# A change to a kernel

A Trainium2 kernel in Tile for eight cores. Each change is traced through the code before it is run; then its result is given, and at the end why.

## The inputs

From the reference program:

~~~python
D_MODEL = 1024
BATCH = 1
SEQ = 512
DEPTH = 1
HEAD_DIM = 64
ATTN_HEADS = 8
DILATION_GROUPS = ((128, 1), (512, 4), (2048, 16))
N_GROUPS = len(DILATION_GROUPS)
ATTN_WIDTH = ATTN_HEADS * HEAD_DIM
QKV_WIDTH = N_GROUPS * ATTN_WIDTH
BLOCK = 128
ROPE_THETA = 10000.0
NEG_INF = -1e30
SSM_GROUP = 16
SSM_GROUPS = 32
SSM_WIDTH = SSM_GROUP * SSM_GROUPS
SSM_STATE = 64
DT_MIN = 1e-3
DT_MAX = 1e-1
N_BRANCH = 2
IN_WIDTH = 3 * QKV_WIDTH + SSM_WIDTH + N_BRANCH * D_MODEL
D_FF = -(-(8 * D_MODEL) // (3 * 256)) * 256
DN_ALPHA = (2.0 * DEPTH) ** 0.25
DN_BETA = (8.0 * DEPTH) ** -0.25
LN_EPS = 1e-5
kernel_name = "dilated_attn_s5_gated_hybrid_deepnorm"
~~~

## The kernel

This version passes the check below. Parts that the changes do not touch are left out, as marked.

~~~python
import math
import ml_dtypes
import numpy as np
import concourse.bass as bass
from concourse import mybir
BF = mybir.dt.bfloat16
F32 = mybir.dt.float32
ALU = mybir.AluOpType
ACT = mybir.ActivationFunctionType
AX = mybir.AxisListType
ALL8 = ("core_a", "core_b", "hbm")
GROUPS = [list(range(8))]
ALPHA = 2.0 ** 0.25
EPS = 1e-5
NEG = -1e30
def input_shard_spec():
    return {
        "ssm_a_re": (None, ALL8, None),
        "ssm_a_im": (None, ALL8, None),
        "ssm_log_dt": (None, ALL8),
        "ssm_b_re": (None, ALL8, None, None),
        "ssm_b_im": (None, ALL8, None, None),
# ... lines 23 to 30 left out
ORDERED = {mybir.EngineType.PE, mybir.EngineType.SP, mybir.EngineType.Pool, mybir.EngineType.Activation, mybir.EngineType.DVE}
def _constants():
# ... lines 33 to 44 left out
    jm = np.zeros((128, 128), np.float32)
# ... lines 46 to 57 left out
    c16 = np.concatenate(
        [eye, small, 0.125 * eye, 0.125 * rot, rot, np.cos(ang), np.sin(ang), m1, m2, jm, ones], axis=1
    ).astype(ml_dtypes.bfloat16)
    pair = 0.5 * (n[:, None] % 64 == n[None, :] % 64).astype(np.float32)
    return c16, pair
def kernel(tc, ins, outs):
    nc = tc.nc
    E = mybir.EngineType
    c16_np, pair_np = _constants()
    c16_d = nc.inline_tensor(c16_np, name="c16")
    pair_d = nc.inline_tensor(pair_np, name="pair")
    with tc.sbuf_pool(name="sb", bufs=1) as P:
        with tc.manual_schedule(engines=ORDERED):
            _body(tc, ins, outs, P, c16_d, pair_d, c16_np.shape[1])
def _body(tc, ins, outs, P, c16_d, pair_d, NC16):
    nc = tc.nc
    PS_ = tc.psum_pool(name="ps", bufs=1)
    PS = PS_.__enter__()
    out = outs[0]
    v, sc, gp, pe, sp = nc.vector, nc.scalar, nc.gpsimd, nc.tensor, nc.sync
    def bank(shape, dt=F32):
        return PS.tile(shape, dt, tag="b", bufs=4, name="bk")
    def wide(shape, dt=F32):
        return PS.tile(shape, dt, tag="s", bufs=2, name="wd")
    f = lambda shape, name, dt=F32: P.tile(shape, dt, name=name)
    pid = sp.partition_id()
    pidg = gp.partition_id()
    c16 = f([128, NC16], "c16s", BF)
    x = ins["x"][0].rearrange("(n r) d -> r n d", r=4)
    xn = P.tile([128, 4, 1024], BF, name="xn", tag="A")
    sp.dma_start(out=c16[:, 0:266], in_=c16_d[:, 0:266])
    ident = c16[:, 0:128]
# ... lines 90 to 94 left out
    jm, ones = c16[:, C0 + 1664 : C0 + 1792], c16[:, C0 + 1792 : C0 + 1920]
    ldt = f([128, 4], "ldt", BF)
    par = f([128, 2, 4], "par", BF)
    for t in range(4):
        sp.dma_start(out=xn[:, t, :], in_=x[t])
    sc.dma_start(out=ldt[:], in_=ins["ssm_log_dt"][0:1, :].broadcast_to([128, 4]))
    for i, nm in enumerate(("ssm_a_re", "ssm_a_im")):
        for h in range(2):
            sc.dma_start(out=par[h * 64 : h * 64 + 64, i, :], in_=ins[nm][0].rearrange("g p -> p g"))
    rows = f([34, 128], "rows", BF)
    bst = f([128, 2, 4, 16], "bst", BF)
    cn = f([64, 2, 2, 64], "cn", BF)
    dvb = f([64, 4], "dvb", BF)
    gp.dma_start(out=rows[32:34], in_=ins["b_gate"][0, 0].rearrange("(j p) -> j p", p=128))
    for i, nm in enumerate(("ln1_g", "ln1_b", "ln2_g", "ln2_b")):
        gp.dma_start(out=rows[i * 8 : i * 8 + 8], in_=ins[nm][0].rearrange("(k p) -> k p", p=128))
    for vv, nm in enumerate(("ssm_c_re", "ssm_c_im")):
        gp.dma_start(out=cn[:, vv], in_=ins[nm][0].rearrange("g h p -> (g h) p").unsqueeze(1).broadcast_to([64, 2, 64]))
    for s_ in range(4):
        gp.dma_start(out=dvb[s_ * 16 : s_ * 16 + 16], in_=ins["ssm_d"][0].rearrange("(g h) -> h g", h=16))
    w_in = ins["w_in"][0].rearrange("(k p) f -> p k f", p=128)
    win = f([128, 8, 896], "win", BF)
    wu, wv, wg = win[:, :, 576:640], win[:, :, 384:576], win[:, :, 640:896]
    col = lambda base, g: bass.ds(pid * 64 + base + g * 512, 64)
    sp.dma_start(out=wu, in_=w_in[:, :, bass.ds(pid * 64 + 4608, 64)])
    for g in range(2):
        sp.dma_start(out=win[:, :, g * 64 : g * 64 + 64], in_=w_in[:, :, col(0, g)])
# ... lines 122 to 124 left out
        sp.dma_start(out=bst[hs, 0], in_=ins[ra][0].rearrange("g p h -> p g h"))
        sp.dma_start(out=bst[hs, 1], in_=ins[rb][0].rearrange("g p h -> p g h"))
    for g in range(2):
        sp.dma_start(out=win[:, :, 128 + g * 64 : 192 + g * 64], in_=w_in[:, :, col(1536, g)])
    sp.dma_start(out=c16[:, 266:NC16], in_=c16_d[:, 266:NC16])
    sp.dma_start(out=win[:, :, 256:320], in_=w_in[:, :, col(0, 2)])
    sp.dma_start(out=win[:, :, 320:384], in_=w_in[:, :, col(1536, 2)])
    for g in range(3):
        sp.dma_start(out=wv[:, :, g * 64 : g * 64 + 64], in_=w_in[:, :, col(3072, g)])
    sp.dma_start(out=wg, in_=w_in[:, :, bass.ds(pid * 256 + 5120, 256)])
    wag = f([128, 8, 1024], "wag", BF)
    sp.dma_start(out=wag[0:64], in_=ins["w_attn_br"][0].rearrange("(R c) f -> c R f", c=64))
    sp.dma_start(out=wag[64:128], in_=ins["w_glu"][0].rearrange("(R c) f -> c R f", c=64))
    wss = f([128, 4, 1024], "wss", BF)
    sp.dma_start(out=wss[:], in_=ins["w_ssm_br"][0].rearrange("(k p) f -> p k f", p=128))
# ... lines 140 to 142 left out
        sp.dma_start(out=wo[:, i * 4 : i * 4 + 4], in_=wod[:, i * 4 : i * 4 + 4])
    wfg = f([128, 8, 352], "wfg", BF)
    wfu = f([128, 8, 352], "wfu", BF)
    sp.dma_start(out=wfg[:], in_=ins["w_ff_gate"][0].rearrange("(k p) f -> p k f", p=128))
    sp.dma_start(out=wfu[:], in_=ins["w_ff_up"][0].rearrange("(k p) f -> p k f", p=128))
    wdd = ins["w_ff_down"][0]
    gb2 = f([128, 2, 512], "gb2", BF)
    pair = f([128, 128], "pair")
    msk = P.tile([128, 4, 512], BF, name="msk", tag="F")
    msk4 = msk[:].rearrange("p r (s n) -> p r s n", s=4)
    gp.memset(msk[:], 0.0)
    gp.affine_select(out=msk4, in_=msk4, pattern=[[1, 4], [-1, 4], [-4, 128]], compare_op=ALU.is_ge, fill=NEG, base=0, channel_multiplier=4)
    gp.affine_select(out=msk4, in_=msk4, pattern=[[-1, 4], [1, 4], [4, 128]], compare_op=ALU.is_ge, fill=NEG, base=128, channel_multiplier=-4)
    caz = f([128, 4, 128], "caz", BF)
    bz = f([128, 4, 176], "bz", BF)
    zr = f([128, 2, 4, 128], "zr", BF)
# ... lines 159 to 161 left out
    yr = f([128, 8, 64], "yr", BF)
    ar = f([64, 8, 64], "ar", BF)
    gr = f([128, 8, 2, 64], "gr", BF)
    ha = f([128, 4, 8, 2, 64], "ha", BF)
    sg = f([128, 8, 64], "sg")
    PIECES = ((0, 1), (2,), (3,))
    pr = [f([128, 8, len(ms), 2, 64], "pr%d" % i, BF) for i, ms in enumerate(PIECES)]
    oall = f([128, 2, 8, 256], "oall", BF)
    dsts = [yr[64:128], ar[:], gr[:], ha[:], sg[:], *[p[:] for p in pr], oall[:]]
    with tc.collective(replica_groups=GROUPS, shared_outs=dsts, sems=14) as cc:
        sems = iter(cc.sems)
        def exchange(dst, src, pattern):
            kind = "repeat" if "S" not in pattern.split("->")[0] else "rearrange"
            s = next(sems)
            cc.remote_dma_broadcast_einops(dst, src, remote_sem=s, **{kind: pattern})
            cc.wait_inc(s, 16, acquire=[dst])
        A2A = "R p S f -> S p R f"
        xT = f([128, 8, 512], "xT", BF)
        def xt(t):
            pst = bank([128, 8, 128], BF)
            for k in range(8):
                pe.transpose(pst[:, k, :], xn[:, t, k * 128 : (k + 1) * 128], ident)
            dst = xT[:, :, t * 128 : (t + 1) * 128]
            if t % 2 == 0:
                v.tensor_copy(dst, pst[:])
            else:
                sc.copy(dst, pst[:])
        MAGIC = 12582912.0
        def frac_(dst, src, tmp):
            v.tensor_scalar(tmp, src, MAGIC, -MAGIC, ALU.add, ALU.add)
            v.tensor_tensor(dst, src, tmp, ALU.subtract)
        b4 = lambda ap, n: ap.unsqueeze(2).broadcast_to([128, 4, n])
        i4 = idx.unsqueeze(1).broadcast_to([128, 4, 128])
        i9 = idx9.unsqueeze(1).broadcast_to([128, 4, 9])
        TWO_PI = 6.2831845
# ... lines 197 to 205 left out
        tn = f([128, 4], "tn")
        tn2 = f([128, 4], "tn2")
# ... lines 208 to 216 left out
        xt(3)
        sc.activation(cs[:], ang[:], ACT.Sin, scale=TWO_PI)
        t4 = f([128, 4], "t4")
        v.tensor_scalar(t4[:], tn[:], 4.0, None, ALU.mult)
        frac_(t4[:], t4[:], tn2[:])
        cang = P.tile([128, 2, 4, 128], F32, name="cang", tag="cang")
        cangt = P.tile([128, 2, 4, 128], F32, name="cangt", tag="cangt")
        v.tensor_tensor(cang[:, 1], b4(t4[:], 128), i4, ALU.mult)
        v.tensor_scalar(cang[:, 0], cang[:, 1], 0.25, None, ALU.add)
        frac_(cang[:], cang[:], cangt[:])
        ctab = f([128, 2, 4, 128], "ctab", BF)
        sc.activation(ctab[:], cang[:], ACT.Sin, scale=TWO_PI)
# ... lines 229 to 233 left out
        r8 = P.tile([128, 4, 128], F32, name="r8", tag="r8")
        gp.tensor_copy(r8[:], mag[:, :, 4:5].broadcast_to([128, 4, 128]))
        gp.memset(r8[:, :, 0:1], 0.0)
        blk = lambda r: slice(r * 128, r * 128 + 128)
# ... lines 238 to 240 left out
        rt = P.tile([128, 3, 3, 512], BF, name="rt", tag="B")
        def qk_mm(i):
            psq = bank([128, 512])
            for k in range(8):
                pe.matmul(psq[:], win[:, k, i * 128 : i * 128 + 128], xT[:, k, :], start=(k == 0), stop=(k == 7))
            sc.copy(rt[:, i, 0, :], psq[:])
        def qk_rot(i):
            v.tensor_tensor(rt[:, i, 1, :], rt[:, i, 0, :], cosT, ALU.mult)
            v.tensor_tensor(rt[:, i, 2, :], rt[:, i, 0, :], sinT, ALU.mult)
        def rope(i):
            if i < 2:
                ps2 = bank([128, 512])
                pe.matmul(ps2[:], iq if i == 0 else ident, rt[:, i, 1, :], start=True, stop=False)
                pe.matmul(ps2[:], rq if i == 0 else rk, rt[:, i, 2, :], start=False, stop=True)
                sc.copy((qa if i == 0 else kb)[:], ps2[:])
            else:
                for j, (a, b) in enumerate(((iq[:, 0:64], rq[:, 0:64]), (ident[:, 64:128], rk[:, 64:128]))):
                    ps2 = bank([128, 512])
                    pe.matmul(ps2[64:128], a, rt[:, i, 1, :], start=True, stop=False)
                    pe.matmul(ps2[64:128], b, rt[:, i, 2, :], start=False, stop=True)
                    sc.copy(qk2[64:128, j, :], ps2[64:128])
# ... lines 262 to 269 left out
        for vv in range(2):
            pe.transpose(ps_c[:, vv, :], cn[:, vv].rearrange("c s p -> c (s p)"), ident[0:64, 0:64])
        ps_p = bank([128, 34], BF)
        pe.transpose(ps_p[:], rows[:], ident[0:34, 0:34])
        cmat = f([128, 2, 4, 16], "cmat")
        sc.copy(cmat[:].rearrange("p v g h -> p v (g h)"), ps_c[:])
        prm = f([128, 34], "prm")
        sc.copy(prm[:], ps_p[:])
        lnf = prm[:, 0:32].rearrange("p (w k) -> p w k", w=4)
        bgp = prm[:, 32:34]
# ... lines 280 to 307 left out
        bb = f([128, 2, 4, 16], "bb")
# ... lines 309 to 315 left out
        ps_ut = bank([64, 4, 128], BF)
        for g in range(4):
            pe.transpose(ps_ut[:, g, :], ub[:, g].rearrange("p s h -> p (s h)"), ident)
        uT = f([64, 4, 128], "uT", BF)
        v.tensor_copy(uT[:], ps_ut[:])
        qk_rot(0)
        qk_mm(1)
        rope(0)
# ... lines 324 to 326 left out
        eT = f([128, 4, 4, 16], "eT", BF)
# ... lines 328 to 330 left out
        v.tensor_tensor(e2[:], jb(mcs[:, 1, :, 5:9]), hb(bb[:, 1]), ALU.mult)
        v.tensor_tensor(eT[:], e1[:], e2[:], ALU.add)
        qk_rot(1)
        t12 = f([128, 2, 4, 5], "t12")
        v.tensor_copy(t12[0:64, 0], mcs[0:64, 0, :, 0:5])
        v.tensor_scalar(t12[64:128, 0], mcs[64:128, 1, :, 0:5], -1.0, None, ALU.mult)
        v.tensor_scalar(t12[0:64, 1], mcs[0:64, 1, :, 0:5], -1.0, None, ALU.mult)
        v.tensor_scalar(t12[64:128, 1], mcs[64:128, 0, :, 0:5], -1.0, None, ALU.mult)
        jb5 = lambda ap: ap.unsqueeze(3).broadcast_to([128, 4, 5, 16])
        hb5 = lambda ap: ap.unsqueeze(2).broadcast_to([128, 4, 5, 16])
        oa = f([128, 4, 5, 16], "oa")
        ob = f([128, 4, 5, 16], "ob")
        oa2 = f([128, 4, 5, 16], "oa2")
        ob2 = f([128, 4, 5, 16], "ob2")
        o2 = f([128, 4, 5, 16], "o2", BF)
        gp.tensor_tensor(oa2[:], jb5(t12[:, 1]), hb5(cmat[:, 0]), ALU.mult)
        gp.tensor_tensor(ob2[:], jb5(t12[:, 0]), hb5(cmat[:, 1]), ALU.mult)
        gp.tensor_tensor(o2[:], oa2[:], ob2[:], ALU.subtract)
        ps_e = bank([64, 4, 128], BF)
        for g in range(4):
            pe.transpose(ps_e[:, g, :], eT[:, g].rearrange("p s h -> p (s h)"), ident)
        em = f([64, 4, 128], "em", BF)
        sc.copy(em[:], ps_e[:])
        rope(1)
        qk_rot(2)
        ps_x = bank([128, 4, 128])
        for g in range(4):
            pe.matmul(ps_x[:, g, :], em[:, g, :], uT[:, g, :], start=True, stop=True)
        zz = f([128, 2, 4, 128], "zz", BF)
        v.tensor_tensor(zz[:, 0], ps_x[:], ctab[:, 0], ALU.mult)
        v.tensor_tensor(zz[:, 1], ps_x[:], ctab[:, 1], ALU.mult)
        va = f([128, 4, 192], "va", BF)
        for t in range(2):
            ps_v = bank([128, 2, 192])
            for i in range(2):
                for k in range(8):
                    pe.matmul(ps_v[:, i, :], xT[:, k, blk(2 * t + i)], wv[:, k, :], start=(k == 0), stop=(k == 7))
            sc.copy(va[:, 2 * t : 2 * t + 2], ps_v[:])
        rope(2)
        ps_z = bank([128, 512])
        pe.matmul(ps_z[:], ident, zz[:, 0].rearrange("p g c -> p (g c)"), start=True, stop=False)
        pe.matmul(ps_z[:], jm, zz[:, 1].rearrange("p g c -> p (g c)"), start=False, stop=True)
        pb = P.tile([128, 4, 768], BF, name="pb", tag="pb")
        ptb = f([128, 4, 6, 128], "ptb", BF)
        st = f([128, 4, 3], "st")
        at = f([64, 8, 64], "at", BF)
        wides = {}
        def scores(r):
            s_ = wides[r] = wide([128, 1024])
            pe.matmul(s_[:, 0:512], ident, msk[:, r, :], start=True, stop=False)
            pe.matmul(s_[:, 0:512], qa[0:64, blk(r)], kb[0:64, :], start=False, stop=True)
            pe.matmul(s_[:, 512:768], ident, m12, start=True, stop=False, skip_group_check=True)
            pe.matmul(s_[:, 512:640], qa[64:128, blk(r)], kb[64:128, blk(r)], start=False, stop=False, skip_group_check=True)
            pe.matmul(s_[:, 640:768], qk2[64:128, 0, blk(r)], qk2[64:128, 1, blk(r)], start=False, stop=True, skip_group_check=True)
            v.tensor_reduce(st[:, r, 0:1], s_[:, 0:768], AX.X, ALU.max, negate=True)
            sc.activation(pb[:, r, :], s_[:, 0:768], ACT.Exp, bias=st[:, r, 0:1], accum_out=st[:, r, 1:2])
        def norm(r):
            v.reciprocal(st[:, r, 2:3], st[:, r, 1:2])
            v.tensor_scalar(pb[:, r, :], pb[:, r, :], st[:, r, 2:3], None, ALU.mult)
        def ptr(r):
            pst = bank([128, 6, 128], BF)
            for j in range(6):
                pe.transpose(pst[:, j, :], pb[:, r, j * 128 : (j + 1) * 128], ident)
            if r % 2 == 0:
                v.tensor_copy(ptb[:, r], pst[:])
            else:
                sc.copy(ptb[:, r], pst[:])
        def pv(r, ps_o):
            for j in range(6):
                lhs = va[:, j, 0:64] if j < 4 else va[:, r, (j - 3) * 64 : (j - 2) * 64]
                pe.matmul(ps_o[:, r, :], lhs, ptb[:, r, j, :], start=(j == 0), stop=(j == 5))
        def at_copy(r, ps_o):
            (v.tensor_copy if r % 2 else sc.copy)(
                at[:].rearrange("p S (r n) -> p r S n", r=4)[:, r],
                ps_o[:, r, :].rearrange("p (S n) -> p S n", S=8),
            )
        scores(0)
        zs = f([128, 4, 128], "zs")
        v.tensor_tensor_scan(zs[:].rearrange("p g c -> p (g c)"), r8[:].rearrange("p g c -> p (g c)"), ps_z[:], 0.0, ALU.mult, ALU.add)
        scores(1)
        norm(0)
        v.tensor_tensor(zr[:, 0, :, 1:128], zs[:, :, 0:127], ctab[:, 0, :, 0:127], ALU.mult)
        v.tensor_tensor(zr[:, 1, :, 1:128], zs[:, :, 0:127], ctab[:, 1, :, 0:127], ALU.mult)
        v.tensor_copy(bz[:, :, 48:64], bb[:, 0])
        v.tensor_tensor(oa[:], jb5(t12[:, 0]), hb5(cmat[:, 0]), ALU.mult)
        v.tensor_tensor(ob[:], jb5(t12[:, 1]), hb5(cmat[:, 1]), ALU.mult)
        v.tensor_tensor(caz[:, :, 48:128].rearrange("p g (j h) -> p g j h", h=16), oa[:], ob[:], ALU.add)
        dvi = f([64, 4, 64], "dvi")
        v.tensor_tensor(
            dvi[:], ident[0:64, 0:64].unsqueeze(1).broadcast_to([64, 4, 64]), dvb[:].unsqueeze(2).broadcast_to([64, 4, 64]), ALU.mult
        )
        bgh = f([128, 2], "bgh")
        gt = f([128, 2, 512], "gt", BF)
        gs = f([128, 8, 2, 64], "gs", BF)
        def gate_mm(j):
            psg = bank([128, 512])
            for k in range(8):
                pe.matmul(psg[:], wg[:, k, j * 128 : (j + 1) * 128], xT[:, k, :], start=(k == 0), stop=(k == 7))
            sc.activation(gt[:, j, :], psg[:], ACT.Tanh, bias=bgh[:, j : j + 1], scale=0.5)
            v.tensor_scalar(
                gs[:, :, j, :].rearrange("p S (r n) -> p r S n", r=4),
                gt[:, j, :].rearrange("p (r S n) -> p r S n", r=4, S=8), 0.5, 0.5, ALU.mult, ALU.add,
            )
        v.tensor_scalar(bgh[:], bgp, 0.5, None, ALU.mult)
        gate_mm(0)
        ptr(0)
        scores(2)
        norm(1)
        ps_o = bank([64, 4, 128])
        pv(0, ps_o)
# ... lines 441 to 445 left out
        dm = f([64, 4, 64], "dm", BF)
        v.tensor_tensor(dm[:], ps_d[0:64], dvi[:], ALU.add)
        ptr(1)
        scores(3)
        norm(2)
        ps_y = bank([128, 4, 64])
        for g in range(4):
            pe.matmul(ps_y[:, g, :], uT[:, g, :], dm[:, g, :], start=True, stop=False)
            pe.matmul(ps_y[:, g, :], zr[:, 0, g, :], caz[:, g, 64:128], start=False, stop=False)
            pe.matmul(ps_y[:, g, :], zr[:, 1, g, :], o2[:, g, 1:5, :].rearrange("p j h -> p (j h)"), start=False, stop=True)
        pv(1, ps_o)
        ptr(2)
        norm(3)
        gy = f([128, 4, 4, 16], "gy", BF)
        sc.activation(gy[:].rearrange("n t g h -> n g t h"), ps_y[:].rearrange("n g (t h) -> n g t h", h=16), ACT.Gelu_apprx_tanh)
        pv(2, ps_o)
        ptr(3)
# ... lines 463 to 466 left out
        v.tensor_copy(ys_[:].rearrange("p S t n -> p t S n"), ps_gt[:].rearrange("p t (S n) -> p t S n", S=8))
        exchange(yr[64:128], ys_[:].rearrange("p S t n -> p S (t n)"), A2A)
        gate_mm(1)
        pv(3, ps_o)
        for r in range(4):
            at_copy(r, ps_o)
        exchange(ar[:], at[:], A2A)
        exchange(gr[:].rearrange("p R j f -> p R (j f)"), gs[:].rearrange("p S j f -> p S (j f)"), A2A)
        PS_.__exit__(None, None, None)
        PS2 = tc.psum_pool(name="ps2", bufs=1)
        PS = PS2.__enter__()
        def bank(shape, dt=F32):
            return PS.tile(shape, dt, tag="c", bufs=8, name="bk")
        wd = P.tile([128, 3, 1024], BF, name="wd", tag="pb")
# ... lines 481 to 483 left out
        gp.dma_start(out=pair[:], in_=pair_d[:, :])
        for i, nm in enumerate(("ln2_g", "ln2_b")):
            for h in range(2):
                gp.dma_start(out=gb2[h * 64 : h * 64 + 64, i], in_=ins[nm][0:1, h * 512 : h * 512 + 512].broadcast_to([64, 512]))
        nj = (128, 128, 96)
        psb = bank([128, 3, 2])
# ... lines 490 to 494 left out
        fbias = f([128, 3, 2], "fbias")
        v.tensor_copy(fbias[:, 0:2], psb[:, 0:2])
        v.tensor_copy(fbias[0:96, 2], psb[0:96, 2])
        for w in (wfg, wfu):
            for k in range(8):
                v.tensor_scalar(w[:, k, :], w[:, k, :], lnf[:, 0, k : k + 1], None, ALU.mult)
        dmy = f([128, 2], "dmy")
        v.memset(dmy[:], 1.0)
        flat = lambda t: t.rearrange("p a b -> p (a b)")
        ps_g = bank([128, 8, 64])
        for m in (4, 5, 6, 7, 0, 1, 2, 3):
            for R in range(8):
                pe.matmul(ps_g[:, m, :], wag[64:128, R, m * 128 : (m + 1) * 128], yr[64:128, R, :], start=(R == 0), stop=(R == 7))
        th = f([128, 4, 64], "th", BF)
        sc.activation(th[:], ps_g[:, 4:8, :], ACT.Tanh, scale=0.5)
        sc.activation(dmy[:, 0:1], dmy[:, 1:2], ACT.Sqrt)
        ysx = f([128, 4, 64], "ysx", BF)
        v.scalar_tensor_tensor(ysx[:], th[:], 1.0, ps_g[:, 0:4, :], ALU.add, ALU.mult)
        ps_a = bank([128, 8, 64])
        for m in range(8):
            for R in range(8):
                pe.matmul(ps_a[:, m, :], wag[0:64, R, m * 128 : (m + 1) * 128], ar[:, R, :], start=(R == 0), stop=(R == 7))
        t1 = f([128, 512], "t1", BF)
        v.tensor_tensor(t1[:], gr[:, 0:4].rearrange("p R j f -> p (R j f)"), flat(ps_a[:]), ALU.mult)
        t2 = f([128, 2, 256], "t2", BF)
        mx = f([128, 8, 64], "mx", BF)
        for h in range(2):
# ... lines 522 to 526 left out
            v.scalar_tensor_tensor(t2[:, h], flat(ps_s[:]), 0.5, gr[:, 4 + 2 * h : 6 + 2 * h].rearrange("p R j f -> p (R j f)"), ALU.mult, ALU.mult)
            v.tensor_tensor(flat(mx[:, h * 4 : h * 4 + 4]), t1[:, h * 256 : h * 256 + 256], t2[:, h], ALU.add)
# ... lines 529 to 545 left out
        dd = f([128, 8, 64], "dd", BF)
        sq = f([128, 8, 64], "sq", BF)
        GA = "R p f -> S p R f"
# ... lines 549 to 554 left out
        ps_t2 = bank([128, 64])
# ... lines 556 to 564 left out
        hT = f([128, 8, 64], "hT", BF)
        v.tensor_tensor(dd[:], dd[:], rs[:].unsqueeze(1).broadcast_to([128, 8, 64]), ALU.mult)
        for k in range(8):
            v.tensor_scalar(hT[:, k, :], dd[:, k, :], lnf[:, 0, k : k + 1], lnf[:, 1, k : k + 1], ALU.mult, ALU.add)
        ac = P.tile([128, 3, 512], BF, name="ac", tag="F")
        tgs = P.tile([128, 2, 512], F32, name="tgs", tag="cangt")
        tus = P.tile([128, 2, 2, 512], BF, name="tus", tag="B")
# ... lines 572 to 592 left out
        ah = P.tile([128, 512], F32, name="ah", tag="cang")
        sc.mul(ah[:], flat(ps_h[:]), ALPHA)
        tiles = {}
        pdall = P.tile([128, 4096], BF, name="pdall", tag="A")
        pds = [
            pdall[:, ms[0] * 1024 : (ms[-1] + 1) * 1024].rearrange("p (S m h f) -> p S m h f", S=8, h=2, f=64) for ms in PIECES
        ]
        def down(p, js):
            for mi, m4 in enumerate(PIECES[p]):
                for h in range(2):
                    if (m4, h) not in tiles:
                        tiles[m4, h] = bank([128, 512])
                    dst = tiles[m4, h]
                    for j in js:
                        c0 = (h * 4 + m4) * 128
                        pe.matmul(dst[:], wd[0 : nj[j], j, c0 : c0 + 128], ac[0 : nj[j], j], start=(j == 0), stop=(j == 2))
                    if j == 2:
                        (sc.copy if h else v.tensor_copy)(pds[p][:, :, mi, h, :], dst[:].rearrange("p (S f) -> p S f", S=8))
            if j == 2:
                exchange(pr[p][:].rearrange("p R m h f -> p R (m h f)"), pds[p].rearrange("p S m h f -> p S (m h f)"), A2A)
        r2 = P.tile([128, 512], F32, name="r2", tag="r8")
        stt = f([128, 2, 6], "stt")
        def gather(p):
            ms = PIECES[p]
            ps_f = bank([128, len(ms), 128])
            for mi, m4 in enumerate(ms):
                for R in range(8):
                    pe.matmul(ps_f[:, mi, :], pr[p][:, R, mi].rearrange("p h f -> p (h f)"), ident, start=(R == 0), stop=(R == 7))
            cs_ = slice(ms[0] * 128, (ms[-1] + 1) * 128)
            v.tensor_tensor(r2[:, cs_], flat(ps_f[:]), ah[:, cs_], ALU.add)
            if p != 1:
                i = p // 2
                v.bn_stats(stt[:, i], r2[:, i * 256 : i * 256 + 256])
# ... lines 626 to 633 left out
        mv = f([128, 2], "mv")
        e2_ = f([128, 2], "e2_")
        v.bn_aggr(mv[:], stt[:])
        v.tensor_copy(e2_[:, 0:1], mv[:, 0:1])
        v.scalar_tensor_tensor(e2_[:, 1:2], mv[:, 0:1], mv[:, 0:1], mv[:, 1:2], ALU.mult, ALU.add)
        ps_q = bank([128, 2])
        pe.matmul(ps_q[:], pair[:], e2_[:], start=True, stop=True)
        sm = f([128, 4], "sm")
        v.tensor_copy(sm[:, 0:2], ps_q[:])
        v.tensor_scalar(sm[:, 2:3], sm[:, 0:1], sm[:, 0:1], None, ALU.mult)
        v.tensor_tensor(sm[:, 3:4], sm[:, 1:2], sm[:, 2:3], ALU.subtract)
        v.tensor_scalar(sm[:, 2:3], sm[:, 3:4], 0.0, EPS, ALU.max, ALU.add)
# ... lines 646 to 654 left out
    outv = out[0].rearrange("(R n r) d -> r n R d", n=16, r=4)
    for c in range(2):
        for h in range(2):
            d0 = h * 512 + c * 256
            for r in range(4):
                (sp if h else sc).dma_start(
                    out=outv[r, :, :, d0 : d0 + 256],
                    in_=oall[h * 64 + r * 16 : h * 64 + r * 16 + 16, c],
                )
    PS2.__exit__(None, None, None)
~~~

## The check

Each version is built for the chip and then run in the instruction-level simulator with its race detector on. The run must end, and the outputs must be finite and agree with the reference within bounds. A version can fail by a data race, a semaphore race, a deadlock, NaN or inf, wrong values, a read of memory that it has not written, or a refusal by the build. The simulator fills memory that was never written with NaN and refuses most reads of bytes that still belong to an earlier tile. Tile gives a tile its slot at its first write; tiles of one tag take their slots in the order in which the code first writes them, while other ready work may be reordered; a deadlock over slots is found when the kernel is built.

## Change 1, to the kernel above

~~~diff
--- before.py
+++ after.py
@@ -58,7 +58,7 @@
     c16 = np.concatenate(
         [eye, small, 0.125 * eye, 0.125 * rot, rot, np.cos(ang), np.sin(ang), m1, m2, jm, ones], axis=1
     ).astype(ml_dtypes.bfloat16)
-    pair = 0.5 * (n[:, None] % 64 == n[None, :] % 64).astype(np.float32)
+    pair = (1.0 / 1024) * (n[:, None] % 64 == n[None, :] % 64).astype(np.float32)
     return c16, pair
 def kernel(tc, ins, outs):
     nc = tc.nc
@@ -80,8 +80,6 @@
     def wide(shape, dt=F32):
         return PS.tile(shape, dt, tag="s", bufs=2, name="wd")
     f = lambda shape, name, dt=F32: P.tile(shape, dt, name=name)
-    pid = sp.partition_id()
-    pidg = gp.partition_id()
     c16 = f([128, NC16], "c16s", BF)
     x = ins["x"][0].rearrange("(n r) d -> r n d", r=4)
     xn = P.tile([128, 4, 1024], BF, name="xn", tag="A")
@@ -97,21 +95,26 @@
     par = f([128, 2, 4], "par", BF)
     for t in range(4):
         sp.dma_start(out=xn[:, t, :], in_=x[t])
-    sc.dma_start(out=ldt[:], in_=ins["ssm_log_dt"][0:1, :].broadcast_to([128, 4]))
+    pid = sp.partition_id()
+    gp.dma_start(out=ldt[:], in_=ins["ssm_log_dt"][0:1, :].broadcast_to([128, 4]))
     for i, nm in enumerate(("ssm_a_re", "ssm_a_im")):
         for h in range(2):
-            sc.dma_start(out=par[h * 64 : h * 64 + 64, i, :], in_=ins[nm][0].rearrange("g p -> p g"))
-    rows = f([34, 128], "rows", BF)
+            gp.dma_start(out=par[h * 64 : h * 64 + 64, i, :], in_=ins[nm][0].rearrange("g p -> p g"))
+    msk = P.tile([128, 4, 512], BF, name="msk", tag="F")
+    msk4 = msk[:].rearrange("p r (s n) -> p r s n", s=4)
+    gp.memset(msk[:], 0.0)
+    rows = f([18, 128], "rows", BF)
     bst = f([128, 2, 4, 16], "bst", BF)
     cn = f([64, 2, 2, 64], "cn", BF)
     dvb = f([64, 4], "dvb", BF)
-    gp.dma_start(out=rows[32:34], in_=ins["b_gate"][0, 0].rearrange("(j p) -> j p", p=128))
-    for i, nm in enumerate(("ln1_g", "ln1_b", "ln2_g", "ln2_b")):
+    gp.dma_start(out=rows[16:18], in_=ins["b_gate"][0, 0].rearrange("(j p) -> j p", p=128))
+    for i, nm in enumerate(("ln1_g", "ln1_b")):
         gp.dma_start(out=rows[i * 8 : i * 8 + 8], in_=ins[nm][0].rearrange("(k p) -> k p", p=128))
     for vv, nm in enumerate(("ssm_c_re", "ssm_c_im")):
         gp.dma_start(out=cn[:, vv], in_=ins[nm][0].rearrange("g h p -> (g h) p").unsqueeze(1).broadcast_to([64, 2, 64]))
     for s_ in range(4):
         gp.dma_start(out=dvb[s_ * 16 : s_ * 16 + 16], in_=ins["ssm_d"][0].rearrange("(g h) -> h g", h=16))
+    pidg = gp.partition_id()
     w_in = ins["w_in"][0].rearrange("(k p) f -> p k f", p=128)
     win = f([128, 8, 896], "win", BF)
     wu, wv, wg = win[:, :, 576:640], win[:, :, 384:576], win[:, :, 640:896]
@@ -148,9 +151,6 @@
     wdd = ins["w_ff_down"][0]
     gb2 = f([128, 2, 512], "gb2", BF)
     pair = f([128, 128], "pair")
-    msk = P.tile([128, 4, 512], BF, name="msk", tag="F")
-    msk4 = msk[:].rearrange("p r (s n) -> p r s n", s=4)
-    gp.memset(msk[:], 0.0)
     gp.affine_select(out=msk4, in_=msk4, pattern=[[1, 4], [-1, 4], [-4, 128]], compare_op=ALU.is_ge, fill=NEG, base=0, channel_multiplier=4)
     gp.affine_select(out=msk4, in_=msk4, pattern=[[-1, 4], [1, 4], [4, 128]], compare_op=ALU.is_ge, fill=NEG, base=128, channel_multiplier=-4)
     caz = f([128, 4, 128], "caz", BF)
@@ -216,16 +216,6 @@
         cs = f([128, 2, 4, 9], "cs")
         xt(3)
         sc.activation(cs[:], ang[:], ACT.Sin, scale=TWO_PI)
-        t4 = f([128, 4], "t4")
-        v.tensor_scalar(t4[:], tn[:], 4.0, None, ALU.mult)
-        frac_(t4[:], t4[:], tn2[:])
-        cang = P.tile([128, 2, 4, 128], F32, name="cang", tag="cang")
-        cangt = P.tile([128, 2, 4, 128], F32, name="cangt", tag="cangt")
-        v.tensor_tensor(cang[:, 1], b4(t4[:], 128), i4, ALU.mult)
-        v.tensor_scalar(cang[:, 0], cang[:, 1], 0.25, None, ALU.add)
-        frac_(cang[:], cang[:], cangt[:])
-        ctab = f([128, 2, 4, 128], "ctab", BF)
-        sc.activation(ctab[:], cang[:], ACT.Sin, scale=TWO_PI)
         xm = f([128, 8, 64], "xm", BF)
         gp.tensor_copy(
             xm[:].rearrange("p k (r n) -> p (k r) n", r=4),
@@ -269,14 +259,14 @@
         ps_c = bank([128, 2, 64], BF)
         for vv in range(2):
             pe.transpose(ps_c[:, vv, :], cn[:, vv].rearrange("c s p -> c (s p)"), ident[0:64, 0:64])
-        ps_p = bank([128, 34], BF)
-        pe.transpose(ps_p[:], rows[:], ident[0:34, 0:34])
+        ps_p = bank([128, 18], BF)
+        pe.transpose(ps_p[:], rows[:], ident[0:18, 0:18])
         cmat = f([128, 2, 4, 16], "cmat")
         sc.copy(cmat[:].rearrange("p v g h -> p v (g h)"), ps_c[:])
-        prm = f([128, 34], "prm")
+        prm = f([128, 18], "prm")
         sc.copy(prm[:], ps_p[:])
-        lnf = prm[:, 0:32].rearrange("p (w k) -> p w k", w=4)
-        bgp = prm[:, 32:34]
+        lnf = prm[:, 0:16].rearrange("p (w k) -> p w k", w=2)
+        bgp = prm[:, 16:18]
         lnb16 = f([128, 8], "lnb16", BF)
         sc.copy(lnb16[:], prm[:, 8:16])
         mcs = f([128, 2, 4, 9], "mcs")
@@ -317,10 +307,9 @@
         for g in range(4):
             pe.transpose(ps_ut[:, g, :], ub[:, g].rearrange("p s h -> p (s h)"), ident)
         uT = f([64, 4, 128], "uT", BF)
-        v.tensor_copy(uT[:], ps_ut[:])
+        sc.copy(uT[:], ps_ut[:])
         qk_rot(0)
         qk_mm(1)
-        rope(0)
         qk_mm(2)
         e1 = f([128, 4, 4, 16], "e1")
         e2 = f([128, 4, 4, 16], "e2")
@@ -330,7 +319,44 @@
         v.tensor_tensor(e1[:], jb(mcs[:, 0, :, 5:9]), hb(bb[:, 0]), ALU.mult)
         v.tensor_tensor(e2[:], jb(mcs[:, 1, :, 5:9]), hb(bb[:, 1]), ALU.mult)
         v.tensor_tensor(eT[:], e1[:], e2[:], ALU.add)
+        rope(0)
+        ps_e = bank([64, 4, 128], BF)
+        for g in range(4):
+            pe.transpose(ps_e[:, g, :], eT[:, g].rearrange("p s h -> p (s h)"), ident)
+        em = f([64, 4, 128], "em", BF)
+        sc.copy(em[:], ps_e[:])
         qk_rot(1)
+        t4 = f([128, 4], "t4")
+        v.tensor_scalar(t4[:], tn[:], 4.0, None, ALU.mult)
+        frac_(t4[:], t4[:], tn2[:])
+        cang = P.tile([128, 2, 4, 128], F32, name="cang", tag="cang")
+        cangt = P.tile([128, 2, 4, 128], F32, name="cangt", tag="cangt")
+        v.tensor_tensor(cang[:, 1], b4(t4[:], 128), i4, ALU.mult)
+        v.tensor_scalar(cang[:, 0], cang[:, 1], 0.25, None, ALU.add)
+        frac_(cang[:], cang[:], cangt[:])
+        ctab = f([128, 2, 4, 128], "ctab", BF)
+        sc.activation(ctab[:], cang[:], ACT.Sin, scale=TWO_PI)
+        va = f([128, 4, 192], "va", BF)
+        def v_mm(t):
+            ps_v = bank([128, 2, 192])
+            for i in range(2):
+                for k in range(8):
+                    pe.matmul(ps_v[:, i, :], xT[:, k, blk(2 * t + i)], wv[:, k, :], start=(k == 0), stop=(k == 7))
+            sc.copy(va[:, 2 * t : 2 * t + 2], ps_v[:])
+        rope(1)
+        ps_x = bank([128, 4, 128])
+        for g in range(4):
+            pe.matmul(ps_x[:, g, :], em[:, g, :], uT[:, g, :], start=True, stop=True)
+        qk_rot(2)
+        v_mm(0)
+        rope(2)
+        zz = f([128, 2, 4, 128], "zz", BF)
+        v.tensor_tensor(zz[:, 0], ps_x[:], ctab[:, 0], ALU.mult)
+        v.tensor_tensor(zz[:, 1], ps_x[:], ctab[:, 1], ALU.mult)
+        v_mm(1)
+        ps_z = bank([128, 512])
+        pe.matmul(ps_z[:], ident, zz[:, 0].rearrange("p g c -> p (g c)"), start=True, stop=False)
+        pe.matmul(ps_z[:], jm, zz[:, 1].rearrange("p g c -> p (g c)"), start=False, stop=True)
         t12 = f([128, 2, 4, 5], "t12")
         v.tensor_copy(t12[0:64, 0], mcs[0:64, 0, :, 0:5])
         v.tensor_scalar(t12[64:128, 0], mcs[64:128, 1, :, 0:5], -1.0, None, ALU.mult)
@@ -346,30 +372,14 @@
         gp.tensor_tensor(oa2[:], jb5(t12[:, 1]), hb5(cmat[:, 0]), ALU.mult)
         gp.tensor_tensor(ob2[:], jb5(t12[:, 0]), hb5(cmat[:, 1]), ALU.mult)
         gp.tensor_tensor(o2[:], oa2[:], ob2[:], ALU.subtract)
-        ps_e = bank([64, 4, 128], BF)
-        for g in range(4):
-            pe.transpose(ps_e[:, g, :], eT[:, g].rearrange("p s h -> p (s h)"), ident)
-        em = f([64, 4, 128], "em", BF)
-        sc.copy(em[:], ps_e[:])
-        rope(1)
-        qk_rot(2)
-        ps_x = bank([128, 4, 128])
-        for g in range(4):
-            pe.matmul(ps_x[:, g, :], em[:, g, :], uT[:, g, :], start=True, stop=True)
-        zz = f([128, 2, 4, 128], "zz", BF)
-        v.tensor_tensor(zz[:, 0], ps_x[:], ctab[:, 0], ALU.mult)
-        v.tensor_tensor(zz[:, 1], ps_x[:], ctab[:, 1], ALU.mult)
-        va = f([128, 4, 192], "va", BF)
-        for t in range(2):
-            ps_v = bank([128, 2, 192])
-            for i in range(2):
-                for k in range(8):
-                    pe.matmul(ps_v[:, i, :], xT[:, k, blk(2 * t + i)], wv[:, k, :], start=(k == 0), stop=(k == 7))
-            sc.copy(va[:, 2 * t : 2 * t + 2], ps_v[:])
-        rope(2)
-        ps_z = bank([128, 512])
-        pe.matmul(ps_z[:], ident, zz[:, 0].rearrange("p g c -> p (g c)"), start=True, stop=False)
-        pe.matmul(ps_z[:], jm, zz[:, 1].rearrange("p g c -> p (g c)"), start=False, stop=True)
+        v.tensor_copy(bz[:, :, 48:64], bb[:, 0])
+        v.tensor_tensor(oa[:], jb5(t12[:, 0]), hb5(cmat[:, 0]), ALU.mult)
+        v.tensor_tensor(ob[:], jb5(t12[:, 1]), hb5(cmat[:, 1]), ALU.mult)
+        v.tensor_tensor(caz[:, :, 48:128].rearrange("p g (j h) -> p g j h", h=16), oa[:], ob[:], ALU.add)
+        dvi = f([64, 4, 64], "dvi")
+        v.tensor_tensor(
+            dvi[:], ident[0:64, 0:64].unsqueeze(1).broadcast_to([64, 4, 64]), dvb[:].unsqueeze(2).broadcast_to([64, 4, 64]), ALU.mult
+        )
         pb = P.tile([128, 4, 768], BF, name="pb", tag="pb")
         ptb = f([128, 4, 6, 128], "ptb", BF)
         st = f([128, 4, 3], "st")
@@ -404,21 +414,6 @@
                 at[:].rearrange("p S (r n) -> p r S n", r=4)[:, r],
                 ps_o[:, r, :].rearrange("p (S n) -> p S n", S=8),
             )
-        scores(0)
-        zs = f([128, 4, 128], "zs")
-        v.tensor_tensor_scan(zs[:].rearrange("p g c -> p (g c)"), r8[:].rearrange("p g c -> p (g c)"), ps_z[:], 0.0, ALU.mult, ALU.add)
-        scores(1)
-        norm(0)
-        v.tensor_tensor(zr[:, 0, :, 1:128], zs[:, :, 0:127], ctab[:, 0, :, 0:127], ALU.mult)
-        v.tensor_tensor(zr[:, 1, :, 1:128], zs[:, :, 0:127], ctab[:, 1, :, 0:127], ALU.mult)
-        v.tensor_copy(bz[:, :, 48:64], bb[:, 0])
-        v.tensor_tensor(oa[:], jb5(t12[:, 0]), hb5(cmat[:, 0]), ALU.mult)
-        v.tensor_tensor(ob[:], jb5(t12[:, 1]), hb5(cmat[:, 1]), ALU.mult)
-        v.tensor_tensor(caz[:, :, 48:128].rearrange("p g (j h) -> p g j h", h=16), oa[:], ob[:], ALU.add)
-        dvi = f([64, 4, 64], "dvi")
-        v.tensor_tensor(
-            dvi[:], ident[0:64, 0:64].unsqueeze(1).broadcast_to([64, 4, 64]), dvb[:].unsqueeze(2).broadcast_to([64, 4, 64]), ALU.mult
-        )
         bgh = f([128, 2], "bgh")
         gt = f([128, 2, 512], "gt", BF)
         gs = f([128, 8, 2, 64], "gs", BF)
@@ -432,12 +427,11 @@
                 gt[:, j, :].rearrange("p (r S n) -> p r S n", r=4, S=8), 0.5, 0.5, ALU.mult, ALU.add,
             )
         v.tensor_scalar(bgh[:], bgp, 0.5, None, ALU.mult)
-        gate_mm(0)
-        ptr(0)
-        scores(2)
-        norm(1)
-        ps_o = bank([64, 4, 128])
-        pv(0, ps_o)
+        scores(0)
+        zs = f([128, 4, 128], "zs")
+        v.tensor_tensor_scan(zs[:].rearrange("p g c -> p (g c)"), r8[:].rearrange("p g c -> p (g c)"), ps_z[:], 0.0, ALU.mult, ALU.add)
+        v.tensor_tensor(zr[:, 0, :, 1:128], zs[:, :, 0:127], ctab[:, 0, :, 0:127], ALU.mult)
+        v.tensor_tensor(zr[:, 1, :, 1:128], zs[:, :, 0:127], ctab[:, 1, :, 0:127], ALU.mult)
         ps_d = bank([128, 4, 64])
         for g in range(4):
             for s_ in range(4):
@@ -445,33 +439,49 @@
                 pe.matmul(ps_d[:, g, :], bz[:, g, a : a + 128], caz[:, g, a : a + 64], start=(s_ == 0), stop=(s_ == 3))
         dm = f([64, 4, 64], "dm", BF)
         v.tensor_tensor(dm[:], ps_d[0:64], dvi[:], ALU.add)
-        ptr(1)
-        scores(3)
-        norm(2)
+        scores(1)
+        norm(0)
         ps_y = bank([128, 4, 64])
         for g in range(4):
             pe.matmul(ps_y[:, g, :], uT[:, g, :], dm[:, g, :], start=True, stop=False)
             pe.matmul(ps_y[:, g, :], zr[:, 0, g, :], caz[:, g, 64:128], start=False, stop=False)
             pe.matmul(ps_y[:, g, :], zr[:, 1, g, :], o2[:, g, 1:5, :].rearrange("p j h -> p (j h)"), start=False, stop=True)
-        pv(1, ps_o)
-        ptr(2)
-        norm(3)
+        gq = f([128, 4, 64], "gq")
+        sc.activation(gq[:], ps_y[:], ACT.Square, scale=math.sqrt(0.044715))
+        v.scalar_tensor_tensor(gq[:], gq[:], 1.0, ps_y[:], ALU.add, ALU.mult)
+        sc.activation(gq[:], gq[:], ACT.Tanh, scale=math.sqrt(2.0 / math.pi))
+        ptr(0)
+        scores(2)
+        norm(1)
         gy = f([128, 4, 4, 16], "gy", BF)
-        sc.activation(gy[:].rearrange("n t g h -> n g t h"), ps_y[:].rearrange("n g (t h) -> n g t h", h=16), ACT.Gelu_apprx_tanh)
-        pv(2, ps_o)
-        ptr(3)
+        v.scalar_tensor_tensor(
+            gy[:].rearrange("n t g h -> n g t h"), gq[:].rearrange("n g (t h) -> n g t h", h=16), 1.0,
+            ps_y[:].rearrange("n g (t h) -> n g t h", h=16), ALU.add, ALU.mult,
+        )
+        ps_o = bank([64, 4, 128])
+        pv(0, ps_o)
+        ptr(1)
         ps_gt = bank([64, 4, 128], BF)
         for t in range(4):
             pe.transpose(ps_gt[:, t, :], gy[:, t].rearrange("n g h -> n (g h)"), ident)
         ys_ = f([64, 8, 4, 16], "ys_", BF)
         v.tensor_copy(ys_[:].rearrange("p S t n -> p t S n"), ps_gt[:].rearrange("p t (S n) -> p t S n", S=8))
         exchange(yr[64:128], ys_[:].rearrange("p S t n -> p S (t n)"), A2A)
+        scores(3)
+        norm(2)
+        gate_mm(0)
+        pv(1, ps_o)
+        ptr(2)
+        pv(2, ps_o)
+        norm(3)
         gate_mm(1)
+        for r in range(3):
+            at_copy(r, ps_o)
+        ptr(3)
         pv(3, ps_o)
-        for r in range(4):
-            at_copy(r, ps_o)
+        at_copy(3, ps_o)
+        exchange(gr[:].rearrange("p R j f -> p R (j f)"), gs[:].rearrange("p S j f -> p S (j f)"), A2A)
         exchange(ar[:], at[:], A2A)
-        exchange(gr[:].rearrange("p R j f -> p R (j f)"), gs[:].rearrange("p S j f -> p S (j f)"), A2A)
         PS_.__exit__(None, None, None)
         PS2 = tc.psum_pool(name="ps2", bufs=1)
         PS = PS2.__enter__()
@@ -485,6 +495,18 @@
         for i, nm in enumerate(("ln2_g", "ln2_b")):
             for h in range(2):
                 gp.dma_start(out=gb2[h * 64 : h * 64 + 64, i], in_=ins[nm][0:1, h * 512 : h * 512 + 512].broadcast_to([64, 512]))
+        dmy = f([128, 2], "dmy")
+        v.memset(dmy[:], 1.0)
+        flat = lambda t: t.rearrange("p a b -> p (a b)")
+        ps_g = bank([128, 8, 64])
+        for m in (4, 5, 6, 7, 0, 1, 2, 3):
+            for R in range(8):
+                pe.matmul(ps_g[:, m, :], wag[64:128, R, m * 128 : (m + 1) * 128], yr[64:128, R, :], start=(R == 0), stop=(R == 7))
+        th = f([128, 4, 64], "th", BF)
+        sc.activation(th[:], ps_g[:, 4:8, :], ACT.Tanh, scale=0.25)
+        sc.activation(dmy[:, 0:1], dmy[:, 1:2], ACT.Sqrt)
+        ysx = f([128, 4, 64], "ysx", BF)
+        v.scalar_tensor_tensor(ysx[:], th[:], 1.0, ps_g[:, 0:4, :], ALU.add, ALU.mult)
         nj = (128, 128, 96)
         psb = bank([128, 3, 2])
         for i, w in enumerate((wfg, wfu)):
@@ -493,39 +515,31 @@
                 for k in range(8):
                     pe.matmul(psb[0:n, j, i : i + 1], w[:, k, j * 128 : j * 128 + n], lnb16[:, k : k + 1], start=(k == 0), stop=(k == 7))
         fbias = f([128, 3, 2], "fbias")
-        v.tensor_copy(fbias[:, 0:2], psb[:, 0:2])
-        v.tensor_copy(fbias[0:96, 2], psb[0:96, 2])
-        for w in (wfg, wfu):
-            for k in range(8):
-                v.tensor_scalar(w[:, k, :], w[:, k, :], lnf[:, 0, k : k + 1], None, ALU.mult)
-        dmy = f([128, 2], "dmy")
-        v.memset(dmy[:], 1.0)
-        flat = lambda t: t.rearrange("p a b -> p (a b)")
-        ps_g = bank([128, 8, 64])
-        for m in (4, 5, 6, 7, 0, 1, 2, 3):
-            for R in range(8):
-                pe.matmul(ps_g[:, m, :], wag[64:128, R, m * 128 : (m + 1) * 128], yr[64:128, R, :], start=(R == 0), stop=(R == 7))
-        th = f([128, 4, 64], "th", BF)
-        sc.activation(th[:], ps_g[:, 4:8, :], ACT.Tanh, scale=0.5)
-        sc.activation(dmy[:, 0:1], dmy[:, 1:2], ACT.Sqrt)
-        ysx = f([128, 4, 64], "ysx", BF)
-        v.scalar_tensor_tensor(ysx[:], th[:], 1.0, ps_g[:, 0:4, :], ALU.add, ALU.mult)
-        ps_a = bank([128, 8, 64])
-        for m in range(8):
-            for R in range(8):
-                pe.matmul(ps_a[:, m, :], wag[0:64, R, m * 128 : (m + 1) * 128], ar[:, R, :], start=(R == 0), stop=(R == 7))
-        t1 = f([128, 512], "t1", BF)
-        v.tensor_tensor(t1[:], gr[:, 0:4].rearrange("p R j f -> p (R j f)"), flat(ps_a[:]), ALU.mult)
+        sc.copy(fbias[:, 0:2], psb[:, 0:2])
+        sc.copy(fbias[0:96, 2], psb[0:96, 2])
+        def gain(ks):
+            for k in ks:
+                for w in (wfg, wfu):
+                    v.tensor_scalar(w[:, k, :], w[:, k, :], lnf[:, 0, k : k + 1], None, ALU.mult)
         t2 = f([128, 2, 256], "t2", BF)
-        mx = f([128, 8, 64], "mx", BF)
         for h in range(2):
             ps_s = bank([128, 4, 64])
             for m in range(4):
                 for k in range(4):
                     c0 = (h * 4 + m) * 128
                     pe.matmul(ps_s[:, m, :], wss[:, k, c0 : c0 + 128], ysx[:, k, :], start=(k == 0), stop=(k == 3))
-            v.scalar_tensor_tensor(t2[:, h], flat(ps_s[:]), 0.5, gr[:, 4 + 2 * h : 6 + 2 * h].rearrange("p R j f -> p (R j f)"), ALU.mult, ALU.mult)
-            v.tensor_tensor(flat(mx[:, h * 4 : h * 4 + 4]), t1[:, h * 256 : h * 256 + 256], t2[:, h], ALU.add)
+            v.scalar_tensor_tensor(t2[:, h], flat(ps_s[:]), 0.25, gr[:, 4 + 2 * h : 6 + 2 * h].rearrange("p R j f -> p (R j f)"), ALU.mult, ALU.mult)
+        gain(range(0, 4))
+        t1 = f([128, 2, 256], "t1", BF)
+        mx = f([128, 8, 64], "mx", BF)
+        for h in range(2):
+            ps_a = bank([128, 4, 64])
+            for m in range(4):
+                c0 = (h * 4 + m) * 128
+                for R in range(8):
+                    pe.matmul(ps_a[:, m, :], wag[0:64, R, c0 : c0 + 128], ar[:, R, :], start=(R == 0), stop=(R == 7))
+            v.tensor_tensor(t1[:, h], gr[:, 2 * h : 2 * h + 2].rearrange("p R j f -> p (R j f)"), flat(ps_a[:]), ALU.mult)
+            v.tensor_tensor(flat(mx[:, h * 4 : h * 4 + 4]), t1[:, h], t2[:, h], ALU.add)
         ps_m = [bank([128, 4, 64]) for _ in range(2)]
         r1 = f([128, 8, 64], "r1", BF)
         for kh in range(2):
@@ -552,6 +566,7 @@
             for qd in (2 * h, 2 * h + 1):
                 exchange(ha[:, qd].rearrange("p R k f -> p R (k f)"), flat(dd[:, 2 * qd : 2 * qd + 2]), GA)
             sc.activation(sq[:, hs], dd[:, hs], ACT.Square)
+        gain(range(4, 8))
         ps_t2 = bank([128, 64])
         for k in range(8):
             pe.matmul(ps_t2[:], ones, sq[:, k], start=(k == 0), stop=(k == 7))
@@ -611,7 +626,10 @@
             if j == 2:
                 exchange(pr[p][:].rearrange("p R m h f -> p R (m h f)"), pds[p].rearrange("p S m h f -> p S (m h f)"), A2A)
         r2 = P.tile([128, 512], F32, name="r2", tag="r8")
-        stt = f([128, 2, 6], "stt")
+        sums = f([128, 2, 2], "sums")
+        junk = f([128, 256], "junk", BF)
+        junk2 = f([128, 256], "junk2", BF)
+        ps_q = bank([128, 2])
         def gather(p):
             ms = PIECES[p]
             ps_f = bank([128, len(ms), 128])
@@ -622,7 +640,9 @@
             v.tensor_tensor(r2[:, cs_], flat(ps_f[:]), ah[:, cs_], ALU.add)
             if p != 1:
                 i = p // 2
-                v.bn_stats(stt[:, i], r2[:, i * 256 : i * 256 + 256])
+                sc.activation(junk[:], r2[:, i * 256 : i * 256 + 256], ACT.Square, accum_out=sums[:, i, 1:2])
+                v.tensor_scalar(junk2[:], r2[:, i * 256 : i * 256 + 256], 1.0, None, ALU.mult, ALU.add, accum_out=sums[:, i, 0:1])
+                pe.matmul(ps_q[:], pair[:], sums[:, i], start=(i == 0), stop=(i == 1))
         down(0, (0,))
         down(0, (1,))
         down(1, (0, 1))
@@ -631,18 +651,11 @@
         down(2, (0, 1, 2))
         for p in range(3):
             gather(p)
-        mv = f([128, 2], "mv")
-        e2_ = f([128, 2], "e2_")
-        v.bn_aggr(mv[:], stt[:])
-        v.tensor_copy(e2_[:, 0:1], mv[:, 0:1])
-        v.scalar_tensor_tensor(e2_[:, 1:2], mv[:, 0:1], mv[:, 0:1], mv[:, 1:2], ALU.mult, ALU.add)
-        ps_q = bank([128, 2])
-        pe.matmul(ps_q[:], pair[:], e2_[:], start=True, stop=True)
         sm = f([128, 4], "sm")
         v.tensor_copy(sm[:, 0:2], ps_q[:])
-        v.tensor_scalar(sm[:, 2:3], sm[:, 0:1], sm[:, 0:1], None, ALU.mult)
-        v.tensor_tensor(sm[:, 3:4], sm[:, 1:2], sm[:, 2:3], ALU.subtract)
-        v.tensor_scalar(sm[:, 2:3], sm[:, 3:4], 0.0, EPS, ALU.max, ALU.add)
+        v.scalar_tensor_tensor(sm[:, 2:3], sm[:, 0:1], sm[:, 0:1], sm[:, 1:2], ALU.mult, ALU.subtract)
+        v.tensor_scalar(sm[:, 2:3], sm[:, 2:3], -1.0, 0.0, ALU.mult, ALU.max)
+        v.tensor_scalar(sm[:, 2:3], sm[:, 2:3], EPS, None, ALU.add)
         v.reciprocal(sm[:, 2:3], sm[:, 2:3])
         sc.activation(sm[:, 3:4], sm[:, 2:3], ACT.Sqrt)
         on = f([128, 512], "on", BF)
@@ -656,9 +669,8 @@
     for c in range(2):
         for h in range(2):
             d0 = h * 512 + c * 256
-            for r in range(4):
-                (sp if h else sc).dma_start(
-                    out=outv[r, :, :, d0 : d0 + 256],
-                    in_=oall[h * 64 + r * 16 : h * 64 + r * 16 + 16, c],
-                )
+            (sp if h else sc).dma_start(
+                out=outv[:, :, :, d0 : d0 + 256],
+                in_=oall[h * 64 : h * 64 + 64, c].rearrange("(r n) R d -> r n R d", r=4),
+            )
     PS2.__exit__(None, None, None)
~~~

### Trace

**Step 1. The hunks, in order.**
- `pair` changes from 0.5 to 1/1024.
- `pid` and `pidg` are read later; `ldt` and `par` loads move from `sc` to `gp`; the `msk` memset (tag "F") moves up; `rows` goes from 34 to 18 partitions.
- `t4`, `cang`, `cangt` and `ctab` move down, behind `qk_rot(1)`.
- `ps_p` and `prm` become 18 wide; `lnf` has two rows; `bgp` is 16:18.
- `uT` is copied by `sc`; `rope(0)`, `ps_e`, `ps_x`, `v_mm`, `zz` and `ps_z` are reordered (tag "b", 4 banks).
- `bz`, `oa`, `ob`, `caz` and `dvi` move up; scan, `ps_d`, `ps_y`, scores, `ptr`, `pv` and the gates are reordered.
- Gelu becomes Square, a multiply, Tanh and a multiply through the new `gq`; scales 0.25 follow.
- The exchanges of `gr` and `ar` swap.
- Tag "c": `ps_g` precedes `psb`; `gain` splits in two; `ps_a` becomes two banks.
- `bn_stats` becomes `sums`, `junk`, `junk2` and an accumulating `ps_q`.
- The output goes out in 4 DMAs instead of 16.

**Step 2. The narrower `rows`.** Writers are `rows[16:18]` for `b_gate`, then `rows[0:8]` and `rows[8:16]` for `ln1_g` and `ln1_b`, so all 18 partitions are written. The transpose gives `[128, 18]`, an even count of 2-byte elements. `lnb16` still reads `prm[:, 8:16]`, which is `ln1_b`; `bgp` matches 16:18. Printed readers use `lnf[:, 0]` and `lnf[:, 1]` only. The dropped ln2 rows have a separate copy in `gb2`.

**Step 3. Is any moved producer now behind its reader?** `pid` is first used by `col` and the `wu` load, below its new line. `msk` is zeroed before both `affine_select` calls. `ctab` is written after `qk_rot(1)`; its printed readers, `zz` and `zr`, come later. `tn` is written in lines left out, so a change of it between the two places cannot be examined. `em` needs `eT`, which is three lines above `rope(0)`; `ps_x` needs `em` and `uT`, both already copied. `oa` and `ob` are named in the t12 block before `v.tensor_tensor(oa[:], ...)`; `dvi` precedes `dm`. Nothing printed reads early.

**Step 4. Can four "b" banks lock?** The order of first writes from `qk_mm(1)` is psq1, psq2, ps2 of rope 0, ps_e, ps2 of rope 1, ps_x, ps_v0, two ps2 of rope 2, ps_v1, ps_z. With ps_x live, ps_v0 and the two ps2 fill the other three slots. ps_v1 takes one that `sc.copy` frees, or that of ps_x. `zz` frees ps_x and waits for `ctab`, whose Sin stands on ScalarE before the copies of rope 1, and whose VectorE inputs stand before `qk_rot(2)`. No release asks for a later PE instruction.

Next, ps_z is freed by the scan, ps_d by `dm`, and ps_y by `gy`. ps_o then stays until `at_copy(3)`, leaving three slots for pst, ps_gt and psg in turn. Each of those is evacuated by an instruction that stands directly behind its matmuls. The "s" tag has two slots: scores(2) waits for Exp of scores(0), which depends on nothing later. No cycle appears.

**Step 5. Engine order around `gq`.** ScalarE runs Exp(1), Square, Tanh, Exp(2). VectorE runs reduce(1), norm(0), the gq multiply, ptr(0) copy, reduce(2), norm(1), gy. Tanh waits for the multiply, which waits for Square; Exp(2) waits for reduce(2). The ps_y reads by two engines are chained by `gq`, so the bank is not read at once. Each VectorE instruction has one PSUM input, `ps_y`, beside SBUF `gq`.

**Step 6. The Gelu algebra.** Square with scale sqrt(0.044715) gives 0.044715·y². Adding 1 and multiplying by y gives y + 0.044715·y³. Tanh takes scale sqrt(2/π). `gy` is (t + 1)·y, twice the Gelu. The doubled `ps_g` then needs scale 0.25 in place of 0.5 in Tanh, and the doubled `ysx` needs 0.25 in place of 0.5 in `t2`. Both lines have it.

**Step 7. `ps_o` read while still being filled.** `at_copy` 0 to 2 now come before `pv(3)`. The groups for r = 0, 1, 2 are closed by `stop=(j == 5)`. A `start` for r = 3 clears bits and not data, as the Trainium skill's PSUM page states. Tile orders two engines' accesses to a bank of one tensor, so the bank collision is closed.

**Step 8. Exchanges.** `next(sems)` is called in one order on every core, so swapping `gr` and `ar` swaps their semaphores everywhere alike. Each wait still counts 16 on its own semaphore. `gr` needs both gates, and both precede it; `at` is full after `at_copy(3)`.

**Step 9. Second half.** `psb` reads `wfg` and `wfu` before `gain(range(0, 4))`, so the bias still sees plain weights. `range(4, 8)` covers the remainder before the `hT` lines; the FFN lines are left out. `ps_a` for h covers m = 4h to 4h+3, and `gr[:, 2h:2h+2]` has 2·2·64 = 256 columns, as `t1[:, h]` has. SBUF growth is about 2 KiB per partition, and the total cannot be formed.

**Step 10. The new statistics.** `gather(0)` fills `r2[:, 0:256]`, `gather(1)` and `gather(2)` the rest, so i = 0 and i = 1 each have 256 written columns. `sums[:, i]` gets the sum from VectorE and the squares from ScalarE before the matmul. Two partitions of 512 elements times 1/1024 give mean and mean square. mean² − E[x²], times −1, max 0, plus EPS is the old variance. `ps_q` opens at i = 0 and closes at i = 1; other matmuls between go to other banks.

**Step 11. The output DMA.** Source: `oall[h * 64 : h * 64 + 64, c].rearrange("(r n) R d -> r n R d", r=4)`. Do the partitions sit in a later dimension? Dim r steps 16 partitions, count 4; dim n steps 1, count 16. The skill's DMA page warns that a non-leading dimension stepping whole partitions mis-addresses on the chip. Walked in order, r = 0 gives partitions 0 to 15, r = 1 gives 16 to 31, r = 3 ends at 63: the two dims are one run of 64 consecutive partitions, not a transposed view. The destination row is R·64 + 4n + r, the same as the old loop wrote. If the pair is taken as one partition run, or addressed flatly, values agree; if the later step is kept inside a partition, wrong bytes are read. The printed lines do not settle which, so this stays open.

**Step 12. Weighing.** Dependences, slots and arithmetic close. The riskiest new access is the split partition view of `oall`; its order matches the replaced loop, `oall[h * 64 + r * 16 : ...]`, which supports but does not prove it. The forecast is a pass, with a large doubt on that line.

Verdict before the run: it passes the check (chance of passing: 57 in 100).

### Result

The version was refused by the build.

~~~text
AssertionError: scalar_tensor_tensor: out lowers to [[256, 128], [16, 4], [64, 4], [1, 16]], which has 3 free dimensions of more than one element; the compiler back end takes at most two besides the partition dimension (contiguous dimensions merge: slice or rearrange the operand so that they do, or issue one scalar_tensor_tensor per outer index) (the compiler back end: "ScalarTensorTensor instruction requires 2D or 3D inputs")
~~~

## Trying a fix

The message concerns the output of a scalar_tensor_tensor. gy is [128, 4, 4, 16] in the order n, t, g, h, so one partition holds 256 elements, t steps 64, g steps 16 and h steps 1. The view "n t g h -> n g t h" therefore lowers to [256, 128], [16, 4], [64, 4], [1, 16]. After the swap neither outer pair merges, which leaves three free dimensions where two are allowed. Change 1 replaced the ScalarE Gelu activation on that view with this v.scalar_tensor_tensor. A repair must issue it once per outer index. Fixing g leaves t at step 64 and h at step 1. Keeping gy's layout leaves the ps_gt transposes unchanged. The other printed scalar_tensor_tensor calls, for the first gq multiply, ysx, t2 and sm, have outputs that merge or have one free dimension.

~~~diff
--- before.py
+++ after.py
@@ -455,8 +455,9 @@
         norm(1)
         gy = f([128, 4, 4, 16], "gy", BF)
-        v.scalar_tensor_tensor(
-            gy[:].rearrange("n t g h -> n g t h"), gq[:].rearrange("n g (t h) -> n g t h", h=16), 1.0,
-            ps_y[:].rearrange("n g (t h) -> n g t h", h=16), ALU.add, ALU.mult,
-        )
+        for g in range(4):
+            v.scalar_tensor_tensor(
+                gy[:, :, g, :], gq[:, g, :].rearrange("n (t h) -> n t h", h=16), 1.0,
+                ps_y[:, g, :].rearrange("n (t h) -> n t h", h=16), ALU.add, ALU.mult,
+            )
         ps_o = bank([64, 4, 128])
         pv(0, ps_o)
~~~

Each of the four calls writes [128, 4, 16] with two free dimensions, and together they cover every g, so gy holds the same (t + 1)·y in the same layout. No tile or byte is added; ps_y is released after the fourth call, still ahead of the ps_gt transposes. The larger risk is what the refusal hid: the split partition view of oall in the output DMA, the accumulator form of tensor_scalar, or left-out lines. These keep the chance moderate. Chance of passing: 72 in 100.

The patched version was refused by the build.

~~~text
ValueError: Unable to balance aps with more than 3 dims for APs out and oall_186 with shapes [4, 16, 8, 256] and [4, 16, 8, 256]; aps [[1024, 4], [4096, 16], [65536, 8], [1, 256]] and [[65536, 4], [4096, 16], [256, 8], [1, 256]]
Generated at kernel.py:673
ant_traceback:   File "test.py", line 546, in test_kernel
_ret = kernel(tc, ins, outs)
File "kernel.py", line 71, in kernel
_body(tc, ins, outs, P, c16_d, pair_d, c16_np.shape[1])
File "kernel.py", line 673, in _body
(sp if h else sc).dma_start(
I-1253: ACT DMACopy wait:S[DMAHW4_88]>=48 wait:S[DMAHOSTGEN0_88]>=64 wait:S[collective_11_88]>=16 out=[sym_ap(out)] in=[sym_ap(oall_186)] queue=qActDynamicHW mode=Copy oob_is_err=True cce_op=AluOpType.bypass single_packet=False ant_dge_precooked=False  update:S[DMAHW4_88]+=16 layer=timed_kernel
~~~

### A second try, on top of the first

The first fault is gone: the build now passes gy and stops at one that it hid, the output DMA. The change drops the loop over r, so one DMA carries [4, 16, 8, 256]. On the out side r steps 1024, n steps 4 · 1024 = 4096, R steps 64 · 1024 = 65536 and d steps 1. None of these merge in that order, so four dimensions remain and the build balances at most three. On the oall_186 side n steps one row of 2 · 8 · 256 = 4096 and r steps 16 rows, 65536; together they walk 64 consecutive partitions, but out's rows do not follow one another in that order. A repair can fix one outer index per DMA. Fixing r leaves [16, 8, 256] and keeps the source at one run of 16 partitions. Fixing R instead would keep the split partition view. Only the lines of this DMA are undone.

~~~diff
--- before.py
+++ after.py
@@ -671,7 +671,8 @@
         for h in range(2):
             d0 = h * 512 + c * 256
-            (sp if h else sc).dma_start(
-                out=outv[:, :, :, d0 : d0 + 256],
-                in_=oall[h * 64 : h * 64 + 64, c].rearrange("(r n) R d -> r n R d", r=4),
-            )
+            for r in range(4):
+                (sp if h else sc).dma_start(
+                    out=outv[r, :, :, d0 : d0 + 256],
+                    in_=oall[h * 64 + r * 16 : h * 64 + r * 16 + 16, c],
+                )
     PS2.__exit__(None, None, None)
~~~

With r fixed, out has steps 4096, 65536, 1 and oall has 4096, 256, 1, three dimensions each, in the form the passing kernel used. The 16 DMAs cover the same rows and columns once. The message comes from one of the last instructions traced, so most other operands are already accepted. Left to fail are races and values, including the sums written through accum_out; steps 7 and 10 speak for these. Chance of passing: 80 in 100.

The patched version passed the check.

The run confirms that both faults are closed for the check: four Gelu calls, one per g, and an output DMA per r pass. The patch cures the fault for the check and adds no needless order. It gives up one hunk of the change, the output in 4 DMAs instead of 16, and splits the last Gelu step into four calls. The first try says that a repair must issue the instruction once per outer index; that is too strong, since the message also allows the operand to be rearranged so that its dimensions merge. The patched version was not run on a chip.

## Why change 1 failed

The rules come from the two messages. `scalar_tensor_tensor` takes at most two free dimensions, and neighbours merge only where the outer step equals inner step times inner count. A DMA is balanced with at most three dimensions, and there all four dimensions of the `out` side, the row indices r, n and R and the column d, stay apart in that order. Before the change, the permuted `gy` view was written by `sc.activation`, which the build accepted, and the loop over r kept each output DMA to three.

On a chip. The build refuses this version, so no program exists and nothing reaches a chip.

The trace in hindsight. Step 5 stopped short, though what it says is true. It tested the operands of the new VectorE instructions only for PSUM inputs. Step 6 then followed only the algebra of the `gy` line. No step wrote out the steps and counts of the `gy` output, or asked whether a view which ScalarE's activation took would also suit `scalar_tensor_tensor`. The printed shape and the rearrange string were enough for that; the limit itself is a build rule.

Step 11 recounted the row R·64 + 4n + r correctly and looked at the partitions of `oall`, but did not count the dimensions that the `out` side keeps once r joins n, R and d. Step 12 forecast a pass; it picked the right line as the riskiest access, for another reason than the one the build gave, and missed `gy`, which was refused first. Whether the split partition view would have been addressed rightly on a chip stays unanswered: the build refused the DMA that held it, and the patched version no longer has it.

Step 3 also miscounts, without effect on its conclusion: the write of `eT` stands directly above `rope(0)`, not three lines above. The Gelu scales of step 6 and the variance arithmetic of step 10 recount correctly, and the patched version, which keeps both, passed.

To carry over. When an elementwise step moves from a ScalarE activation to `scalar_tensor_tensor`, write out the step and count of each operand's free dimensions, merge the contiguous ones, and check that no more than two are left. When a loop of DMAs is folded into one, count the dimensions of both sides too, the partition dimension included, against the three that a DMA can take.
